# A change to a kernel

A Trainium2 kernel in raw Bass. Each change is traced through the code before it is run; then its result is given, and at the end why.

## The inputs

From the reference program:

~~~python
D_MODEL = 1024
BATCH = 1
SEQ = 256
DEPTH = 1
DEC_BATCH = 1
DEC_SEQ = 2048
PAST_LEN = 128
GRID_W = 64
EPS = 1e-6
N_HEADS = 8
N_KV_HEADS = 2
HEAD_DIM = 64
D_ATTN = N_HEADS * HEAD_DIM
D_KV = N_KV_HEADS * HEAD_DIM
Q_BLOCK = 128
ROPE_THETA = 10000.0
SSM_HEADS = 8
SSM_HEAD_DIM = 64
D_SSM = SSM_HEADS * SSM_HEAD_DIM
SSM_STATE = 64
SSM_GROUPS = 2
CONV_K = 5
CHUNK = 128
D_XBC = D_SSM + 2 * SSM_GROUPS * SSM_STATE
D_MIX = D_ATTN + D_SSM
D_IN_PROJ = D_ATTN + 2 * D_KV + D_SSM + D_XBC + 2 * SSM_HEADS
N_EGROUPS = 4
EXPERTS_PER_GROUP = 8
N_EXPERTS = N_EGROUPS * EXPERTS_PER_GROUP
TOP_K = 2
D_EXPERT = 512
MOE_BLOCK = 128
N_MOD = 6
kernel_name = "hymba_axial_gqa_bissd_hmoe_encoder"
~~~

The reference program's inputs, by name, type and shape:

~~~text
x_prompt: float32 [1, 256, 1024]
x_sample: float32 [1, 2048, 1024]
c_prompt: float32 [1, 1024]
c_sample: float32 [1, 1024]
w_ada: float32 [1, 1024, 6144]
b_ada: float32 [1, 6144]
norm1_g: float32 [1, 1024]
w_in: float32 [1, 1024, 2064]
q_norm_g: float32 [1, 64]
k_norm_g: float32 [1, 64]
attn_out_g: float32 [1, 512]
conv_w: float32 [1, 5, 1, 768]
conv_b: float32 [1, 768]
a_log: float32 [1, 2, 8]
dt_bias: float32 [1, 2, 8]
d_skip: float32 [1, 8]
ssm_norm_g: float32 [1, 512]
w_out: float32 [1, 1024, 1024]
norm2_g: float32 [1, 1024]
w_rg: float32 [1, 1024, 4]
b_rg: float32 [1, 4]
w_re: float32 [1, 4, 1024, 8]
b_re: float32 [1, 4, 8]
w1: float32 [1, 32, 1024, 512]
w3: float32 [1, 32, 1024, 512]
w2: float32 [1, 32, 512, 1024]
final_g: float32 [1024]
~~~

## The kernel

This version passes the check below. Parts that the changes do not touch are left out, as marked.

~~~python
import itertools
import math
from contextlib import ExitStack
import numpy as np
import concourse.bass as bass
from concourse import mybir
F32 = mybir.dt.float32
I32 = mybir.dt.int32
F32R = mybir.dt.float32r
ALU = mybir.AluOpType
ACT = mybir.ActivationFunctionType
AX = mybir.AxisListType
P = 128
D = 1024
KC = D // P
S_PROMPT, S_SAMPLE = 256, 2048
T = S_PROMPT + S_SAMPLE
NT = T // P
NT0 = S_PROMPT // P
ST = 256
NST = T // ST
HD = 64
NH, NKV = 8, 2
# ... lines 24 to 26 left out
SSM_H, SSM_G, SSM_N = 8, 2, 64
D_SSM = 512
D_XBC = D_SSM + 2 * SSM_G * SSM_N
XC = D_XBC // P
# ... lines 31 to 42 left out
MOD_FIRST, MOD_LAST, MOD_PART = 2 * D, 5 * D, 512
MOD_SIDE = 3
TABLE_BLOCKS = MAX_BLOCKS + 4
def wait(eng, sem, value):
    if not (isinstance(value, int) and value <= 0):
        eng.wait_ge(sem, value)
def wait_alone(eng, sem, value, passed):
    if isinstance(value, int):
        wait(eng, sem, value)
    else:
        eng.wait_ge(sem, value)
        eng.sem_inc(passed, 1)
class Tally:
    def __init__(self, eng, sem):
        self.eng, self.sem, self.base, self.n = eng, sem, 0, 0
# ... lines 58 to 65 left out
    def at(self, base):
        self.base, self.n = base, 0
def rows_of(vector, n, length, offset=0):
    return bass.AP(tensor=vector.tensor, offset=offset, ap=[[0, n], [1, length]])
# ... lines 70 to 73 left out
def setup_phase(nc, I, S, R):
    ctx = ExitStack()
    with ctx:
        def sb(name, shape, dt=F32):
            return ctx.enter_context(nc.sbuf_tensor(name, shape, dt))
        def sem(name):
            return ctx.enter_context(nc.semaphore(name))
        NV = 16 + 8 + 8 + TAPS * XC + XC + 4 + 4
        HALF, SIDES = MOD_PART // 2, 2
# ... lines 83 to 89 left out
        ps_m = ctx.enter_context(nc.psum_tensor("ps_mod", [P, 2, 512], F32))
# ... lines 91 to 104 left out
        def _(sp):
            at = 0
# ... lines 107 to 149 left out
                    last = nc.tensor.transpose(ps_x[:, j, k, :], xhat[:, j, k * P:(k + 1) * P], S["ident"][:, :])
# ... lines 151 to 167 left out
            nc.tensor.transpose(ps_c[:, 0:NV], rows[:, :], S["ident"][0:NV, 0:NV]).then_inc(cols_ready, 1)
# ... lines 169 to 191 left out
            nc.vector.tensor_copy(S["cols"][:, :], ps_c[:, 0:NV]).then_inc(cols_done, 1)
# ... lines 193 to 223 left out
def input_phase(nc, I, S, R):
    ctx = ExitStack()
    with ctx:
        def sb(name, shape, dt=F32):
            return ctx.enter_context(nc.sbuf_tensor(name, shape, dt))
        def sem(name):
            return ctx.enter_context(nc.semaphore(name))
# ... lines 231 to 247 left out
        ps_o = ctx.enter_context(nc.psum_tensor("ps_proj", [P, 3, 512], F32))
        consts_in, pool_zero = sem("consts_in"), sem("pool_zero")
# ... lines 250 to 255 left out
        var_ready, rms_ready, qr_ready = sem("head_var_ready"), sem("head_rms_ready"), sem("qr_ready")
# ... lines 257 to 263 left out
        def _(sp):
            def load_x(s):
                for j in range(2):
                    wait_alone(sp, xhat_ready, s * 2 - 1 + j, S["passed"])
                    sp.dma_start(x[:, j, :], I["x_sample"][0, bass.ds((s - 1) * ST + j * P, P), :]).then_inc(x_in[j], 16)
# ... lines 269 to 346 left out
        def _(pe):
# ... lines 348 to 352 left out
                    last = nc.tensor.transpose(ps_x[:, k, :], xhat[:, j, k * P:(k + 1) * P], S["ident"][:, :])
                last.then_inc(x_turned, 1)
            def project(p, j, r, parts):
                at = 0
                for c0, n in parts:
                    for k in range(KC):
                        last = nc.tensor.matmul(ps_o[:, r, at:at + n], n1T[:, p, k, j * P:(j + 1) * P], w[:, k, c0:c0 + n],
                                                start=(k == 0), stop=(k == KC - 1))
                    at += n
                last.then_inc(proj[r], 1)
# ... lines 363 to 373 left out
                    last = nc.tensor.transpose(ps_q[0:HD, h, :], qr[:, j, h * HD:(h + 1) * HD], S["ident"][:, :])
# ... lines 375 to 377 left out
                    last = nc.tensor.transpose(ps_k[0:HD, h, :], qr[:, j, (NH + h) * HD:(NH + h + 1) * HD], S["ident"][:, :])
# ... lines 379 to 408 left out
        def _(dve):
# ... lines 410 to 418 left out
            def heads(s, g, j):
# ... lines 420 to 440 left out
            def keep_qk(s, j):
# ... lines 442 to 444 left out
                nc.vector.tensor_tensor(qTs[HD:P, :, :].bitcast(F32R), ps_q[0:HD, :, :], qTs[0:HD, :, :], ALU.subtract).then_inc(q_staged, 1)
                dve.wait_ge(k_turned, s * 2 + j + 1)
                cols = bass.ds(s * ST + j * P, P)
                nc.vector.tensor_scalar(S["kT1"][0:HD, :, cols], ps_k[0:HD, 0:NKV, :], 1.0, None, ALU.mult)
                split.link(nc.vector.tensor_scalar(S["kT2"][0:HD, :, cols], ps_k[0:HD, 0:NKV, :], 1.0, None, ALU.mult))
                nc.vector.tensor_tensor(S["kT2"][HD:P, :, cols], ps_k[0:HD, 0:NKV, :], S["kT2"][0:HD, :, cols].bitcast(F32),
                                        ALU.subtract).then_inc(k_kept, 1)
# ... lines 452 to 464 left out
            dve.wait_ge(consts_in, 48)
# ... lines 466 to 500 left out
def attention_phase(nc, I, S, R, g):
    first = NT0 * g
    NQ = (NT - NT0) if g else NT0
    KT = NQ
    GQ = NH // NKV
    W = GQ * P
    PART = min(512, KT * P)
    H = KT * P // PART
    NM = NH * H
    HALF = KT // 2
# ... lines 511 to 518 left out
    with ctx:
        def sb(name, shape, dt=F32):
            return ctx.enter_context(nc.sbuf_tensor(f"{name}_{g}", shape, dt))
        def sem(name):
            return ctx.enter_context(nc.semaphore(f"{name}_{g}"))
# ... lines 524 to 542 left out
        ps_m = ctx.enter_context(nc.psum_tensor(f"ps_max_{g}", [P, 2, 512], F32))
        ps_s = ctx.enter_context(nc.psum_tensor(f"ps_scores_{g}", [P, 2, 1024], F32))
        ps_o = ctx.enter_context(nc.psum_tensor(f"ps_attn_{g}", [P, NKV, GQ, P], F32))
# ... lines 546 to 548 left out
        acc_ready, oT_ready, den_ready, o_turned, o_taken = (
            sem(n) for n in ("acc_ready", "oT_ready", "den_ready", "o_turned", "o_taken"))
        fold_ready, ones_ready = sem("fold_ready"), sem("ones_ready")
        block = ctx.enter_context(nc.Block())
        def is_last(t):
            return isinstance(t, int) and t == NQ - 1
        def load_scan(sp):
            for name in ("dt_bias", "a_log", "d_skip"):
                sp.dma_start(S[name][:, :], rows_of(I[name], P, S[name].shape[1])).then_inc(S["ssm_smalls"], 16)
# ... lines 558 to 560 left out
            for c in range(XC):
                for a, b, col in ((0, S_PROMPT, CONV_BASE[0]), (S_PROMPT, T, CONV_BASE[1])):
                    dst = S["cT"][:, a:b] if c == XC - 1 else xb[:, c, a:b]
                    sp.dma_start(dst, rows[:, c, col:col + b - a]).then_inc(S["ssm_in"][c], 16)
# ... lines 565 to 575 left out
        def _(sp):
            def load(dst, t, hi, done):
                rows = slice(0, HD) if hi else slice(HD, P)
                sp.dma_start(dst.bitcast(F32), R["qT"][rows, :, bass.ds((t + first) * P, P)]).then_inc(done, 16)
# ... lines 580 to 592 left out
            for j in range(NJ):
                sp.dma_start(bada[side_rows(j), j // MOD_SIDE, :], rows_of(I["b_ada"], 2, MOD_PART, MOD_FIRST + j * MOD_PART)).then_inc(bada_in, 16)
                k0 = 0 if j else KC // 2
                sp.dma_start(wada[:, j * KC + k0 - KC // 2:(j + 1) * KC - KC // 2, :], wv[:, k0:, mod_cols(MOD_FIRST, j)]).then_inc(ada_in[j // MOD_SIDE], 16)
            for t, p in query_tiles(sp, NQ):
                if not is_last(t):
                    wait_alone(sp, scores, t * NS, S["passed"])
                    load_q(t + 1, 1 - p)
                if not (isinstance(t, int) and t >= NQ - 2):
                    wait_alone(sp, m_scores, (t + 1) * NM, S["passed"])
                    load_for_max(t + 2, p)
                if not (isinstance(t, int) and t == 0):
                    wait_alone(sp, o_taken, t * NKV, S["passed"])
                    sp.dma_start(R["mix"][bass.ds((t + first - 1) * P, P), 0:NH * HD],
                                 ob[:, 1 - p, :, :].rearrange("p h d -> p (h d)")).then_inc(stored[1 - p], 16)
            sp.wait_ge(o_taken, NQ * NKV)
            sp.dma_start(R["mix"][(NQ + first - 1) * P:(NQ + first) * P, 0:NH * HD], ob[:, 1, :, :].rearrange("p h d -> p (h d)")).then_inc(stored[1], 16)
# ... lines 610 to 617 left out
        def _(pe):
# ... lines 619 to 631 left out
                    last = nc.tensor.matmul(ps_m[HD:HD + 1, h // 4, (h % 4) * P:(h % 4 + 1) * P], nm[:, p, h:h + 1], S["ident"][:, :],
                                            start=(h % 4 == 0), stop=(h % 4 == 3), skip_group_check=True)
                last.then_inc(row_ready, 1)
            def score(t, p, n):
# ... lines 636 to 640 left out
                heads = slice(kv * GQ, (kv + 1) * GQ)
                for u in range(2):
                    cols = slice((first + k + u) * P, (first + k + u + 1) * P)
# ... lines 644 to 647 left out
            def weigh(t, p, n):
                kv, k = n // HALF, 2 * (n % HALF)
                if n % HALF == 0:
                    wait(pe, o_taken, t * NKV + kv - 1)
# ... lines 652 to 684 left out
            for n in range(NJ // MOD_SIDE):
# ... lines 686 to 689 left out
                for k in range(KC):
                    for j in range(n * MOD_SIDE, (n + 1) * MOD_SIDE):
                        at = j * KC + k - KC // 2
# ... lines 693 to 696 left out
        def _(act):
            def take_row(t, p):
                act.wait_ge(row_ready, t + 1)
                act.activation(ql[HD:HD + 1, p, :, :], ps_m[HD:HD + 1, :, :].rearrange("p b (h n) -> p (b h) n", n=P), ACT.Copy).then_inc(q_ready, 1)
# ... lines 701 to 707 left out
            def follow(t, p, step):
                if (at := late(t, p, step, D_OT)) and last_of_group(at[2]):
                    kv = at[2] // HALF
                    act.wait_ge(pv_done, at[0] * NS + at[2] + 1)
                    wait(act, o_turned, (at[0] - 1) * NKV + kv + 1)
                    act.activation(oT[:, kv, :, :], ps_o[:, kv, :, :], ACT.Copy).then_inc(oT_ready, 1)
# ... lines 714 to 723 left out
        def _(dve):
            def maximum(t, p, n):
                dve.wait_ge(m_scores, t * NM + n + 1)
                nc.vector.tensor_reduce(mx[:, p, n // H, n % H:n % H + 1], ps_m[:, n % 2, 0:PART], AX.X, ALU.max).then_inc(m_taken, 1)
# ... lines 728 to 731 left out
            def add(t, p, n):
                kv, group, at = n // HALF, t * NKV + n // HALF, n % HALF
# ... lines 734 to 748 left out
            def take(t, p, kv):
                dve.wait_ge(o_turned, t * NKV + kv + 1)
                wait(dve, stored[p], (t - p) * 8)
                nc.vector.reciprocal(den[:, kv, :], ps_o[:, kv, :, HD]).then_inc(den_ready, 1)
                dve.wait_ge(den_ready, t * NKV + kv + 1)
                nc.vector.tensor_tensor(ob[:, p, kv * GQ:(kv + 1) * GQ, :], ps_o[:, kv, :, 0:HD],
                                        den[:, kv, :].rearrange("p (h o) -> p h o", o=1).to_broadcast([P, GQ, HD]), ALU.mult).then_inc(o_taken, 1)
# ... lines 756 to 760 left out
            nc.vector.tensor_tensor(fold[:, :], S["ident"][:, 0:HD], S["ident"][:, HD:P], ALU.add).then_inc(fold_ready, 1)
# ... lines 762 to 779 left out
def ssm_phase(nc, I, S, R):
    ctx = ExitStack()
    H, N2, W = SSM_H, 2 * SSM_H, D_SSM
    GW = W // SSM_G
    HG = SSM_H // SSM_G
    ACS, EA, DT, DTDE, CD, NACS = range(6)
    with ctx:
        def sb(name, shape, dt=F32):
            return ctx.enter_context(nc.sbuf_tensor(name, shape, dt))
        def sem(name):
            return ctx.enter_context(nc.semaphore(name))
        xb = S["x_and_B"][:, :].rearrange("p (c t) -> p c t", c=XC - 1)
        cT, stats, stb, y, masks = S["cT"], S["stats"], S["back_states"], S["y"], S["masks"]
        bias, aneg, dskip = S["dt_bias"], S["a_log"], S["d_skip"]
        work = sb("dt_work", [P, 5, NT, N2])
# ... lines 795 to 797 left out
        sacs = sb("diag_sums", [P, N2, P])
        sm = sb("chunk_stats", [P, 2, 6, N2])
# ... lines 800 to 802 left out
        e = sb("decays", [P, 2, 2, H, P])
# ... lines 804 to 815 left out
        xs_ready, sacs_ready, sm_ready, turned, xt_ready, cbd_ready = (sem(n) for n in ("xs_ready", "sacs_ready", "sm_ready", "turned", "xt_ready", "cbd_ready"))
        bc_ready, e_ready, g_ready, xd_ready, barred_ready = (sem(n) for n in ("bc_ready", "e_ready", "g_ready", "xd_ready", "barred_ready"))
# ... lines 818 to 821 left out
        def _(gp):
            gp.memset(carry[:, :, :], 0.0).then_inc(cleared, 1)
            gp.wait_ge(stats_ready, 1)
            gp.wait_ge(silu_done, XC)
            def split_c(c, p):
                wait_alone(gp, turned, c - 1, S["passed"])
                t = bass.ds(c * P, P)
# ... lines 829 to 838 stand in the diff
                wait_alone(gp, sm_ready, c + 1, S["passed"])
                wait_alone(gp, y_ready, c - 1, S["passed"])
                x3 = xt[:, p, 0:W].rearrange("p (h d) -> p h d", h=H)
                for n, (what, d) in enumerate(((DT, 0), (DT, 1), (DTDE, 0), (DTDE, 1), (None, 0))):
                    f = dskip[:, :] if what is None else sm[:, p, what, d * H:(d + 1) * H]
                    last = nc.gpsimd.tensor_tensor(xd[:, p, n, :].rearrange("p (h d) -> p h d", h=H), x3,
                                                   f.rearrange("p (h o) -> p h o", o=1).to_broadcast([P, H, SSM_N]), ALU.mult)
# ... lines 846 to 857 stand in the diff
            act.wait_ge(smalls, 64)
            own.link(act.activation(aneg[:, :], aneg[:, :], ACT.Exp))
            act.wait_ge(prep_d, 1)
            own.link(act.activation(work[:, 1], work[:, 0], ACT.Abs))
            own.link(act.activation(work[:, 1], work[:, 1], ACT.Exp, scale=-1.0))
# ... lines 863 to 870 left out
            act.activation(stats[:, :, EA, :], stats[:, :, ACS, :], ACT.Exp)
            act.activation(stats[:, :, CD, :], work[:, 4], ACT.Exp)
            own.link(act.activation(work[:, 0], work[:, 1], ACT.Exp))
            act.wait_ge(silu_done, XC)
            def copy_chunk(c, p):
                wait_alone(act, turned, c - 1, S["passed"])
                wait_alone(act, yof_ready, c - 1, S["passed"])
                t = bass.ds(c * P, P)
                act.activation(xs[:, p, :, :], xb[:, :, t], ACT.Copy)
                act.activation(cc[:, p, :], cT[:, t], ACT.Copy).then_inc(xs_ready, 1)
            def rows(c, p):
# ... lines 882 to 885 left out
                act.activation(xt[:, p, 0:W], b_x[:, :], ACT.Copy)
                act.activation(xt[:, p, W:], b_c[:, 0:3 * P], ACT.Copy).then_inc(xt_ready, 1)
            def exps(c, p, d):
                act.wait_ge(sm_ready, c + 1)
                act.wait_ge(bc_ready, c * 2 + d + 1)
                wait(act, yd_ready, c - 1)
                for h in range(H):
                    last = act.activation(e[:, p, d, h, :], b_a[:, h * P:(h + 1) * P], ACT.Exp, bias=sm[:, p, NACS, d * H + h:d * H + h + 1])
                last.then_inc(e_ready, 1)
            def keep_back(c):
                wait_alone(act, st_ready, c + 1, S["passed"])
                for g in range(SSM_G):
                    r = slice(g * SSM_N, (g + 1) * SSM_N)
                    last = act.activation(stb[r, bass.ds(c * -1 + (NT - 1), 1), :], b_s[r, 1, g * GW:(g + 1) * GW].rearrange("p (o n) -> p o n", o=1), ACT.Copy)
# ... lines 900 to 905 left out
            for c, p in query_tiles(act, NT):
                if not (isinstance(c, int) and c == NT - 1):
# ... lines 908 to 910 left out
                    if not (isinstance(c, int) and c == NT - 2):
# ... lines 912 to 916 left out
        def _(pe):
            pe.wait_ge(smalls, 64)
            pe.wait_ge(prep_d, 12)
            nc.tensor.matmul(b_x[:, 0:NT * H], masks[:, 0, :], work[:, 0, :, 0:H], start=True, stop=True).then_inc(sums_ready, 1)
            nc.tensor.matmul(b_c[:, 0:NT * H], masks[:, 1, :], work[:, 0, :, H:N2], start=True, stop=True).then_inc(sums_ready, 1)
            nc.tensor.matmul(b_y[:, 0:NT * N2], masks[:, 2, :], work[:, 0].rearrange("p c h -> p (c h)"), start=True, stop=True).then_inc(sums_ready, 1)
            def turn(c, p):
                pe.wait_ge(xs_ready, c + 1)
                pe.wait_ge(cbd_ready, c + 1)
                wait(pe, xt_ready, c)
                for n in range(4):
                    nc.tensor.transpose(b_x[:, n * P:(n + 1) * P], xs[:, p, n, :], S["ident"][:, :])
# ... lines 929 to 940 stand in the diff
                pe.wait_ge(xd_ready, c + 1)
                wait(pe, carry_ready, c)
                wait(pe, stb_ready, c)
                for d in range(2):
# ... lines 945 to 950 left out
            def inside(c, p, d):
                pe.wait_ge(g_ready, c * 2 + d + 1)
                for h in range(H):
                    last = nc.tensor.matmul(b_y[:, h * SSM_N:(h + 1) * SSM_N], e[:, p, d, h, :], xd[:, p, d, h * SSM_N:(h + 1) * SSM_N],
                                            start=(d == 0 and h == 0), stop=(d == 1 and h == H - 1), skip_group_check=True)
# ... lines 956 to 961 left out
            for c, p in query_tiles(pe, NT):
                more = not (isinstance(c, int) and c == NT - 1)
# ... lines 964 to 973 left out
        def _(dve):
# ... lines 975 to 977 left out
            bc = bias[:, :].rearrange("p (o h) -> p o h", o=1).to_broadcast([P, NT, N2])
# ... lines 979 to 990 left out
            own.link(nc.vector.tensor_tensor(stats[:, :, DT, :], w0, w3, ALU.add))
            nc.vector.tensor_copy(identr[:, :], S["ident"][:, :]).then_inc(barred_ready, 1)
            nc.vector.tensor_scalar(barred[:, :, :], masks[:, 0:2, :], -1.0, 1.0e9, ALU.add, ALU.mult).then_inc(barred_ready, 1)
            nw = aneg[:, :].rearrange("p (o h) -> p o h", o=1).to_broadcast([P, NT, N2])
            own.link(nc.vector.scalar_tensor_tensor(w0, stats[:, :, DT, :], -1.0, nw, ALU.mult, ALU.mult))
            dve.wait_ge(sums_ready, 3)
            nc.vector.tensor_copy(stats[:, :, ACS, 0:H], b_x[:, 0:NT * H].rearrange("p (c h) -> p c h", c=NT))
# ... lines 998 to 1011 left out
            def stage(c, p):
                wait(dve, xd_ready, c - 1)
                wait(dve, e_ready, c * 2 - 2)
                nc.vector.tensor_scalar(sm[:, p], stats[:, bass.ds(c, 1), :, :].rearrange("p o k h -> p (o k) h"), 1.0, None, ALU.mult).then_inc(sm_ready, 1)
# ... lines 1016 to 1021 left out
            def carry_on(c, p):
                dve.wait_ge(st_ready, c + 1)
                wait(dve, yof_ready, c)
                for g in range(SSM_G):
                    r, cols = slice(g * SSM_N, (g + 1) * SSM_N), slice(g * GW, (g + 1) * GW)
# ... lines 1027 to 1030 left out
                for g in range(SSM_G):
                    r, cols = slice(g * SSM_N, (g + 1) * SSM_N), slice(g * GW, (g + 1) * GW)
# ... lines 1033 to 1055 left out
def back_phase(nc, I, S, R):
    ctx = ExitStack()
    H, W = SSM_H, D_SSM
    GW, HG = W // SSM_G, SSM_H // SSM_G
    EA, CD = 1, 4
    SLOTS, PARTS = 4, 3
    with ctx:
        def sb(name, shape, dt=F32):
            return ctx.enter_context(nc.sbuf_tensor(name, shape, dt))
        def sem(name):
            return ctx.enter_context(nc.semaphore(name))
        cT, stats, stb, y = S["cT"], S["stats"], S["back_states"], S["y"]
# ... lines 1068 to 1083 left out
        def _(sp):
# ... lines 1085 to 1088 left out
            sp.dma_start(S["w_out"][:, :, :], I["w_out"].rearrange("l (k p) n -> p (l k) n", p=P)).then_inc(S["w_out_loaded"], 16)
# ... lines 1090 to 1110 left out
        def _(dve):
            for r, g in groups:
                nc.vector.tensor_copy(decay[r, :, :], stats[r, :, CD, H + g * HG:H + (g + 1) * HG]).then_inc(decay_ready, 1)
            dve.wait_ge(decay_ready, SSM_G)
            def decay_into(k):
                wait(dve, carried, k - 1)
                f = decay[:, chunk(k), :].rearrange("p (h o) -> p h o", o=1).to_broadcast([P, HG, SSM_N])
# ... lines 1118 to 1122 left out
            def scale(k):
# ... lines 1124 to 1127 left out
                ea = stats[:, chunk(k), EA, H:2 * H].rearrange("p (g h o) -> p g h o", g=SSM_G, o=1).to_broadcast([P, SSM_G, HG, SSM_N])
# ... lines 1129 to 1156 left out
def output_phase(nc, I, S, R):
    ctx = ExitStack()
    with ctx:
        def sb(name, shape, dt=F32):
            return ctx.enter_context(nc.sbuf_tensor(name, shape, dt))
        def sem(name):
            return ctx.enter_context(nc.semaphore(name))
        NR = NG + NE
        w = S["w_out"]
        wr = sb("router_w", [P, KC, NR])
        br = sb("router_b", [P, NR])
        gate = sb("gate1_rows", [P, 2, D])
# ... lines 1169 to 1190 stand in the diff
        block = ctx.enter_context(nc.Block())
# ... lines 1192 to 1208 stand in the diff
                    sp.dma_start(dst[:, g, :], rows_of(R["mod"], P, D, (g * 6 + k) * D)).then_inc(consts_in, 16)
            with nc.allow_non_contiguous_dma(reason="router weights, a few columns each"):
                sp.dma_start(wr[:, :, 0:NG], I["w_rg"].rearrange("l (k p) n -> p (l k) n", p=P)).then_inc(consts_in, 16)
                for g in range(NG):
                    sp.dma_start(wr[:, :, NG + g * EG:NG + (g + 1) * EG], I["w_re"][0, g].rearrange("(k p) n -> p k n", p=P)).then_inc(consts_in, 16)
            sp.dma_start(br[:, 0:NG], rows_of(I["b_rg"], P, NG)).then_inc(consts_in, 16)
# ... lines 1215 to 1221 stand in the diff
                wait_alone(sp, n2_ready, t + 1, S["passed"])
                sp.dma_start(R["n2"][rows, :], n2[:, p, :]).then_inc(n2_out[p], 16)
            for p in range(2):
                sp.wait_ge(h_out[p], 16 * NT // 2)
                sp.wait_ge(n2_out[p], 16 * NT // 2)
        @block.scalar
        def _(act):
            own = Tally(act, act_own)
            def mix_rms(t, p):
                act.wait_ge(m_in[p], (t - p) * 8 + 16)
                for n, (a, b) in enumerate(SPANS):
                    last = act.activation(junk[:, a:b], m[:, p, a:b], ACT.Square, scale=(b - a) ** -0.5, accum_out=st[:, p, 0, n:n + 1])
                own.link(last)
                act.activation(st[:, p, 1, :], st[:, p, 0, :], ACT.Sqrt, bias=S["eps"][:, :]).then_inc(rms_ready, 1)
            def h_rms(t, p):
                act.wait_ge(h_ready, t + 1)
                own.link(act.activation(junk[:, :], h[:, p, :], ACT.Square, accum_out=hs[:, p, 0:1]))
                act.activation(hs[:, p, 1:2], hs[:, p, 0:1], ACT.Sqrt, scale=1.0 / D, bias=S["eps"][:, :]).then_inc(hs_ready, 1)
# ... lines 1240 to 1250 stand in the diff
            take_n2T(NT - 1, 1)
        @block.tensor
# ... lines 1253 to 1259 stand in the diff
            def turn_n2(t, p):
                pe.wait_ge(n2_ready, t + 1)
                wait(pe, nT_ready, t)
# ... lines 1263 to 1275 stand in the diff
                wait(pe, r_taken, t)
                for k in range(KC):
                    last = nc.tensor.matmul(ps_r[:, 0:NR], n2T[:, p, k, :], wr[:, k, :], start=(k == 0), stop=(k == KC - 1))
                last.then_inc(r_ready, 1)
            pe.wait_ge(consts_in, 16 * 14)
            pe.wait_ge(S["w_out_loaded"], 16)
# ... lines 1282 to 1292 stand in the diff
            route(NT - 2, 0)
            route(NT - 1, 1)
        @block.vector
        def _(dve):
            own = Tally(dve, dve_own)
            def norm_mix(t, p):
# ... lines 1299 to 1310 stand in the diff
                nc.vector.tensor_tensor(h[:, p, :], ps_o[:, :], gate[:, g, :], ALU.mult).then_inc(o_taken, 1)
                dve.wait_ge(o_taken, t + 1)
                dve.wait_ge(x_in[p], (t - p) * 8 + 16)
                nc.vector.tensor_tensor(h[:, p, :], h[:, p, :], x[:, p, :], ALU.add).then_inc(h_ready, 1)
            def norm2(t, p, g):
                dve.wait_ge(hs_ready, t + 1)
                wait(dve, n2_out[p], (t - p) * 8)
                wait(dve, n_turned, t - 1)
                own.link(nc.vector.reciprocal(hs[:, p, 2:3], hs[:, p, 1:2]))
                own.link(nc.vector.scalar_tensor_tensor(n2[:, p, :], h[:, p, :], hs[:, p, 2:3], a2[:, g, :], ALU.mult, ALU.mult))
                nc.vector.tensor_tensor(n2[:, p, :], n2[:, p, :], s2[:, g, :], ALU.add).then_inc(n2_ready, 1)
            def take_logits(t):
# ... lines 1323 to 1341 stand in the diff
            take_logits(NT - 2)
            take_logits(NT - 1)
def load_weights(sp, I, S, e, j, names, done):
    for name in names:
        src = I[name][0, bass.ds(e, 1), :, :].rearrange("o (k p) n -> p (o k) n", p=P)
        n = D if name == "w2" else DE
        dst = S["w2"][:, j, :] if name == "w2" else S["w13"][:, j, ("w1", "w3").index(name), :]
        sp.dma_start(dst.rearrange("p (k n) -> p k n", n=n), src).then_inc(done, 16)
def route_phase(nc, I, S, R):
# ... lines 1351 to 1354 left out
    with ctx:
        def sb(name, shape, dt=F32):
            return ctx.enter_context(nc.sbuf_tensor(name, shape, dt))
        def sem(name):
            return ctx.enter_context(nc.semaphore(name))
# ... lines 1360 to 1391 left out
        def _(sp):
            sp.dma_start(rank_w[:, :], I["const_rank"]).then_inc(loaded, 16)
            sp.dma_start(ones[:, :], I["const_masks"][:, 2, :]).then_inc(loaded, 16)
            sp.dma_start(tables[:, :], rows_of(I["const_tables"], P, 12 + MB)).then_inc(loaded, 16)
            for j in range(NJ):
                cols = mod_cols(MOD_LAST, j)
                sp.dma_start(bada[side_rows(j), :], rows_of(I["b_ada"], 2, MOD_PART, cols.start)).then_inc(ada_in, 16)
                sp.dma_start(wada[:, j], I["w_ada"].rearrange("l (k p) n -> p (l k) n", p=P)[:, :, cols]).then_inc(ada_in, 16)
# ... lines 1400 to 1441 left out
        def _(dve):
# ... lines 1443 to 1456 left out
            V.tensor_tensor(gk[:, 2], lg, over(g1[:, 0, :], NG), ALU.subtract).then_inc(both, 1)
# ... lines 1458 to 1465 left out
            V.tensor_tensor(g1[:, 5, :], g1[:, 2, :], g1[:, 1, :], ALU.subtract).then_inc(both, 1)
# ... lines 1467 to 1544 left out
def expert_phase(nc, I, S, R):
    ctx = ExitStack()
    MB = MAX_BLOCKS
    PIECES, RING, PW = 12, 3, 2048
    UP_END, DOWN_END = (3, 7), (9, 11)
    with ctx:
        def sb(name, shape, dt=F32):
            return ctx.enter_context(nc.sbuf_tensor(name, shape, dt))
        def sem(name):
            return ctx.enter_context(nc.semaphore(name))
# ... lines 1555 to 1562 left out
        wh = sb("weights_rounded", [P, RING, PW], F32R)
        wl = sb("weights_rest", [P, RING, PW], F32R)
# ... lines 1565 to 1593 left out
        def _(sp):
            sp.dma_start(table[:, :, :], R["row_ids"].rearrange("(p b) o -> p b o", p=P)).then_inc(table_in, 16)
            with sp.Fori(1, NE // 2) as i:
                for j in range(2):
                    before = sp.value_load(S["first_block"][0:1, bass.ds(i * 2 + j - 1, 1)], min_val=0, max_val=MB)
                    e = sp.value_load(S["turn_expert"][0:1, bass.ds(i * 2 + j, 1)], min_val=0, max_val=NE - 1)
                    wait_alone(sp, up_split, before + 1, S["passed"])
                    wait_alone(sp, up_in[j], i * 32, S["passed"])
                    load_weights(sp, I, S, e, j, ("w1", "w3"), up_in[j])
                    wait_alone(sp, down_split, before + 1, S["passed"])
                    wait_alone(sp, down_in[j], i * 16, S["passed"])
# ... lines 1605 to 1609 left out
        def _(gp):
            n = pairs(gp)
            def gather(b, j, turn):
                wait_alone(gp, xg_in[j], turn * 16, S["passed"])
                nc.gpsimd.tensor_copy(idx[:, j, :].rearrange("p (a o) -> p a o", a=1), table[:, bass.ds(b, 1), :]).then_inc(idx_ready, 1)
                wait_alone(gp, idx_ready, b + 1, S["passed"])
                wait_alone(gp, turned, b * 2 - 2, S["passed"])
                gp.indirect_dma_start(xg[:, j, :], None, R["n2"], bass.IndirectOffsetOnAxis(ap=idx[:, j, 0:1], axis=0)).then_inc(xg_in[j], 16)
            def scatter(b, j, turn):
                nc.gpsimd.tensor_copy(didx[:, j, :].rearrange("p (a o) -> p a o", a=1), table[:, bass.ds(b, 1), :]).then_inc(didx_ready, 1)
                wait_alone(gp, didx_ready, b + 1, S["passed"])
                wait_alone(gp, y_taken, b * 2 + 4, S["passed"])
# ... lines 1622 to 1636 left out
            for j in range(2):
                wait_alone(gp, xg_in[j], n * 16 + (32 - 16 * j), S["passed"])
# ... lines 1639 to 1646 left out
                    last = nc.tensor.transpose(ps_x[:, k, :], xg[:, j, c0:c0 + P], S["ident"][:, :])
# ... lines 1648 to 1671 left out
                    last = nc.tensor.transpose(ps_h[:, c, :], hb[:, j, c * P:(c + 1) * P], S["ident"][:, :])
# ... lines 1673 to 1707 left out
        def _(act):
# ... lines 1709 to 1711 left out
            def round_weights(i, s, buf):
                if s % PIECES in (0, 4):
                    for j in range(2):
                        wait_alone(act, up_in[j], buf[1 + j] * 32, S["passed"])
                if s % PIECES in (8, 10):
                    for j in range(2):
                        wait_alone(act, down_in[j], buf[1 + j] * 16, S["passed"])
                wait_alone(act, used, i * PIECES + s + 1, S["passed"])
                act.activation(split_piece(wh, s), raw_piece(s, buf[0]), ACT.Copy).then_inc(hi_done, 1)
            def round_x(b, j, r):
                act.wait_ge(turned, b * 2 + r + 1)
                act.activation(xh[:, j, r * 4:r * 4 + 4, :], ps_x[:, :, :], ACT.Copy).then_inc(xh_done, 1)
# ... lines 1724 to 1734 left out
            first = of_block(0)
# ... lines 1736 to 1769 left out
        def _(dve):
# ... lines 1771 to 1791 left out
            first = buffer_of(0)
# ... lines 1793 to 1823 left out
def combine_phase(nc, I, S, R, O):
    ctx = ExitStack()
    RING = 6
    with ctx:
        def sb(name, shape, dt=F32):
            return ctx.enter_context(nc.sbuf_tensor(name, shape, dt))
        def sem(name):
            return ctx.enter_context(nc.semaphore(name))
# ... lines 1832 to 1837 left out
        junk = sb("squares_end", [P, D])
        st = sb("end_stat", [P, 3, 3])
        consts_in = sem("consts_in_c")
        h_in, y_in, stored = ([sem(f"{n}{j}") for j in range(RING)] for n in ("h_in_c", "rows_in", "stored_c"))
        a_ready, summed, gated, res_ready, st_ready, inv_ready, o_ready, act_own = (
# ... lines 1843 to 1849 left out
        def _(sp):
            def load(t):
                wait(sp, gated, t - RING + 1)
                for k in range(2):
                    sp.dma_start(y[:, t % RING, k, :], R["y"][t * P + k * T:(t + 1) * P + k * T, :]).then_inc(y_in[t % RING], 16)
                wait(sp, res_ready, t - RING + 1)
                sp.dma_start(h[:, t % RING, :], R["h"][t * P:(t + 1) * P, :]).then_inc(h_in[t % RING], 16)
# ... lines 1857 to 1862 left out
            for t in range(NT):
# ... lines 1864 to 1866 left out
                dst = O["sample"][0, (t - NT0) * P:(t - NT0 + 1) * P, :] if group(t) else O["prompt"][0, t * P:(t + 1) * P, :]
# ... lines 1868 to 1910 left out
def clear_released(nc):
    numbers = sorted(nc.released_uncleared_semaphores)
    with nc.Block() as block:
        @block.gpsimd
        def _(gp):
            first = previous = numbers[0]
            for n in numbers[1:] + [None]:
                if n != previous + 1:
                    gp.sem_clear(range(first, previous + 1))
                    first = n
                previous = n if n is not None else previous
def program(nc, I, O):
# ... lines 1923 to 1926 left out
    S = {}
    keep = ExitStack()
    with keep:
        def sb(name, shape, dt=F32, stack=keep, side=None):
            S[name] = stack.enter_context(nc.sbuf_tensor(name, shape, dt, side=side))
        S["passed"] = keep.enter_context(nc.semaphore("passed"))
        S["pool_dma"] = {n: keep.enter_context(nc.semaphore(n)) for n in (
            "zero_out", "scattered", "xg_in0", "xg_in1", "y_out0", "y_out1")}
        sb("ident", [P, P])
        sb("eps", [P, 1])
        sb("cols", [P, 16 + 8 + 8 + TAPS * XC + XC + 4 + 4])
# ... lines 1938 to 1963 left out
            sb("x_and_B", [P, (XC - 1) * T], stack=out, side="right")
# ... lines 1965 to 1972 left out
        with out:
            S["w_out"] = S["x_and_B"][:, 0:KC * D].rearrange("p (k n) -> p k n", k=KC)
            S["w_out_loaded"] = out.enter_context(nc.semaphore("w_out_loaded"))
            with scan:
                sb("stats", [P, NT, 6, 2 * SSM_H], stack=scan)
# ... lines 1978 to 2011 left out
def kernel(**inputs):
# ... lines 2013 to 2018 left out
    I = {name: nc.dram_tensor(f"in_{name}", a.shape, mybir.dt.from_np(a.dtype), kind="ExternalInput").ap()
         for name, a in arrays.items()}
    O = {"prompt": nc.dram_tensor("out_prompt", (1, S_PROMPT, D), F32, kind="ExternalOutput").ap(),
         "sample": nc.dram_tensor("out_sample", (1, S_SAMPLE, D), F32, kind="ExternalOutput").ap()}
# ... lines 2023 to 2025 left out
~~~

## The check

Each version is built for the chip and then run in the instruction-level simulator with its race detector on. The run must end, and the outputs must be finite and agree with the reference within bounds. A version can fail by a data race, a semaphore race, a deadlock, NaN or inf, wrong values, a read of memory that it has not written, or a refusal by the build. The simulator fills memory that was never written with NaN and refuses most reads of bytes that still belong to an earlier tile.

## Change 1, to the kernel above

~~~diff
--- before.py
+++ after.py
@@ -829,10 +829,11 @@
                 nc.gpsimd.tensor_tensor(cbd[:, p], cT[:, t].rearrange("p (o n) -> p o n", o=1).to_broadcast([P, SSM_G, P]),
                                         masks[:, 3, 0:SSM_G].rearrange("p (g o) -> p g o", o=1).to_broadcast([P, SSM_G, P]),
                                         ALU.mult).then_inc(cbd_ready, 1)
-            def diag_sums(c, p):
-                wait_alone(gp, bc_ready, c * 2, S["passed"])
-                nc.gpsimd.tensor_tensor(sacs[:, :, :], S["ident"][:, :].rearrange("p (o n) -> p o n", o=1).to_broadcast([P, N2, P]),
-                                        stats[:, bass.ds(c, 1), ACS, :].rearrange("p o h -> p (o h)").rearrange("p (h o) -> p h o", o=1).to_broadcast([P, N2, P]),
+            def diag_sums(c, d):
+                wait_alone(gp, bc_ready, c * 2 + d - 1, S["passed"])
+                heads = slice(d * H, (d + 1) * H)
+                nc.gpsimd.tensor_tensor(sacs[:, heads, :], S["ident"][:, :].rearrange("p (o n) -> p o n", o=1).to_broadcast([P, H, P]),
+                                        stats[:, bass.ds(c, 1), ACS, heads].rearrange("p o h -> p (o h)").rearrange("p (h o) -> p h o", o=1).to_broadcast([P, H, P]),
                                         ALU.mult).then_inc(sacs_ready, 1)
             def scale_x(c, p):
                 wait_alone(gp, xt_ready, c + 1, S["passed"])
@@ -846,12 +847,17 @@
                 last.then_inc(xd_ready, 1)
             split_c(0, 0)
             diag_sums(0, 0)
+            diag_sums(0, 1)
+            split_c(1, 1)
+            diag_sums(1, 0)
             scale_x(0, 0)
             for c, p in query_tiles(gp, NT):
                 if not (isinstance(c, int) and c == NT - 1):
-                    split_c(c + 1, 1 - p)
-                    diag_sums(c + 1, 1 - p)
+                    diag_sums(c + 1, 1)
                     scale_x(c + 1, 1 - p)
+                    if not (isinstance(c, int) and c == NT - 2):
+                        split_c(c + 2, p)
+                        diag_sums(c + 2, 0)
         @block.scalar
         def _(act):
             own = Tally(act, prep_a)
@@ -929,12 +935,13 @@
                 nc.tensor.transpose(b_c[:, 0:P], xs[:, p, 4, :], S["ident"][:, :])
                 nc.tensor.matmul(b_c[:, P:3 * P], xs[:, p, 4, :], cbd[:, p, :, :], start=True, stop=True).then_inc(turned, 1)
             def spread(c, d):
-                pe.wait_ge(sacs_ready, c + 1)
+                pe.wait_ge(sacs_ready, c * 2 + d + 1)
                 wait(pe, e_ready, c * 2 + d)
                 bars = barred[:, d, :].rearrange("p (o n) -> p o n", o=1).to_broadcast([P, 4, P])
                 for n in range(2):
                     nc.tensor.matmul(b_a[:, n * 512:(n + 1) * 512], masks[:, 2, :], sacs[:, d * H + n * 4:d * H + n * 4 + 4, :],
                                      start=True, stop=False)
+                for n in range(2):
                     last = nc.tensor.matmul(b_a[:, n * 512:(n + 1) * 512], identr[:, :], bars, start=False, stop=True)
                 last.then_inc(bc_ready, 1)
             def states(c, p):
@@ -1169,22 +1176,28 @@
         a2 = sb("scale2_rows", [P, 2, D])
         s2 = sb("shift2_rows", [P, 2, D])
         g2 = sb("norm2_row", [P, D])
+        gains = sb("mix_gain_row", [P, D])
         m = sb("mix_rows", [P, 2, D])
         x = sb("residual_rows", [P, 2, D])
-        mT = sb("mix_T", [P, 2, KC, P])
+        mT_first = S["x_and_B"][:, KC * D:KC * D + D].rearrange("p (k n) -> p k n", k=KC)
+        mTh = sb("mix_T_rounded", [P, 2, KC, P], F32R)
+        mTl = sb("mix_T_rest", [P, 2, KC, P], F32R)
+        wh = sb("w_out_rounded", [P, KC, D], F32R)
+        wl = sb("w_out_rest", [P, KC, D], F32R)
         h = sb("h_rows", [P, 2, D])
         n2 = sb("n2_rows", [P, 2, D])
         n2T = sb("n2_T", [P, 2, KC, P])
-        junk = sb("squares_out", [P, D])
+        junk = S["x_and_B"][:, KC * D + D:KC * D + 2 * D]
         st = sb("mix_stat", [P, 2, 3, 3])
         hs = sb("h_stat", [P, 2, 3])
         ps_m = ctx.enter_context(nc.psum_tensor("ps_mixT", [P, KC, P], F32))
         ps_n = ctx.enter_context(nc.psum_tensor("ps_n2T", [P, KC, P], F32))
         ps_o = ctx.enter_context(nc.psum_tensor("ps_out", [P, D], F32))
         ps_r = ctx.enter_context(nc.psum_tensor("ps_router", [P, 512], F32))
-        consts_in = sem("consts_in_o")
+        consts_in, gains_in = sem("consts_in_o"), sem("mix_gain_in")
         m_in, x_in, h_out, n2_out = ([sem(f"{n}{j}") for j in range(2)] for n in ("m_in", "res_in", "h_out", "n2_out"))
-        rms_ready, mn_ready, m_turned, mT_ready, o_ready, o_taken = (sem(n) for n in ("mix_rms_ready", "mn_ready", "m_turned", "mT_ready", "o_ready", "o_taken_o"))
+        rms_ready, mn_ready, m_turned, o_ready, o_taken = (sem(n) for n in ("mix_rms_ready", "mn_ready", "m_turned", "o_ready", "o_taken_o"))
+        mTh_ready, mTl_ready, wh_ready, wl_ready = (sem(n) for n in ("mT_rounded_ready", "mT_rest_ready", "w_out_rounded_ready", "w_out_rest_ready"))
         h_ready, hs_ready, n2_ready, n_turned, nT_ready, r_ready, r_taken = (
             sem(n) for n in ("h_ready", "hs_ready", "n2_ready", "n_turned", "nT_ready", "r_ready", "r_taken"))
         act_own, dve_own = sem("act_own_o"), sem("dve_own_o")
@@ -1192,17 +1205,24 @@
         SPANS = ((0, 512), (512, 768), (768, 1024))
         def is_last(t):
             return isinstance(t, int) and t == NT - 1
+        def before_last(t):
+            return isinstance(t, int) and t >= NT - 2
         def group(t):
             return 0 if isinstance(t, int) and t < NT0 else 1
         @block.sync
         def _(sp):
-            def load(t, p):
-                wait_alone(sp, mn_ready, t - 1, S["passed"])
+            def load_mix(t, p):
+                wait_alone(sp, m_turned, t - 1, S["passed"])
                 sp.dma_start(m[:, p, :], R["mix"][bass.ds(t * P, P), :]).then_inc(m_in[p], 16)
+            def load_x(t, p):
                 wait_alone(sp, h_ready, t - 1, S["passed"])
                 src = I["x_sample"][0, bass.ds((t - NT0) * P, P), :] if group(t) else I["x_prompt"][0, t * P:(t + 1) * P, :]
                 sp.dma_start(x[:, p, :], src).then_inc(x_in[p], 16)
-            load(0, 0)
+            load_mix(0, 0)
+            for name, at in (("attn_out_g", 0), ("ssm_norm_g", 512)):
+                sp.dma_start(gains[:, at:at + 512], rows_of(I[name], P, 512)).then_inc(gains_in, 16)
+            load_mix(1, 1)
+            load_x(0, 0)
             sp.dma_start(g2[:, :], rows_of(I["norm2_g"], P, D)).then_inc(consts_in, 16)
             for g in range(2):
                 for dst, k in ((gate, 2), (s2, 3), (a2, 4)):
@@ -1215,7 +1235,9 @@
             sp.dma_start(br[:, NG:NR], rows_of(I["b_re"], P, NE)).then_inc(consts_in, 16)
             for t, p in query_tiles(sp, NT):
                 if not is_last(t):
-                    load(t + 1, 1 - p)
+                    load_x(t + 1, 1 - p)
+                if not before_last(t):
+                    load_mix(t + 2, p)
                 rows = bass.ds(t * P, P)
                 wait_alone(sp, h_ready, t + 1, S["passed"])
                 sp.dma_start(R["h"][rows, :], h[:, p, :]).then_inc(h_out[p], 16)
@@ -1240,11 +1262,23 @@
             def take_n2T(t, p):
                 act.wait_ge(n_turned, t + 1)
                 act.activation(n2T[:, p], ps_n[:, :, :], ACT.Copy).then_inc(nT_ready, 1)
+            def round_mT(t, p):
+                act.wait_ge(m_turned, t + 1)
+                wait(act, o_ready, t - 1)
+                dst = mT_first[:, :, :] if isinstance(t, int) and t == 0 else mTh[:, p]
+                act.activation(dst, ps_m[:, :, :], ACT.Copy).then_inc(mTh_ready, 1)
             mix_rms(0, 0)
+            mix_rms(1, 1)
+            round_mT(0, 0)
+            act.wait_ge(S["w_out_loaded"], 16)
+            for k in range(KC):
+                act.activation(wh[:, k, :], w[:, k, :], ACT.Copy).then_inc(wh_ready, 1)
             for t, p in query_tiles(act, NT):
-                own.at(1 + t * 2)
+                own.at(2 + t * 2)
                 if not is_last(t):
-                    mix_rms(t + 1, 1 - p)
+                    round_mT(t + 1, 1 - p)
+                if not before_last(t):
+                    mix_rms(t + 2, p)
                 if not (isinstance(t, int) and t == 0):
                     take_n2T(t - 1, 1 - p)
                 h_rms(t, p)
@@ -1253,7 +1287,8 @@
         def _(pe):
             def turn_mix(t, p):
                 pe.wait_ge(mn_ready, t + 1)
-                wait(pe, mT_ready, t)
+                wait(pe, mTh_ready, t)
+                wait(pe, mTl_ready, t - 1)
                 for k in range(KC):
                     last = nc.tensor.transpose(ps_m[:, k, :], m[:, p, k * P:(k + 1) * P], S["ident"][:, :])
                 last.then_inc(m_turned, 1)
@@ -1263,13 +1298,26 @@
                 for k in range(KC):
                     last = nc.tensor.transpose(ps_n[:, k, :], n2[:, p, k * P:(k + 1) * P], S["ident"][:, :])
                 last.then_inc(n_turned, 1)
+            def project_first():
+                pe.wait_ge(mTh_ready, 1)
+                for n in range(2):
+                    for k in range(KC):
+                        last = nc.tensor.matmul(ps_o[:, n * 512:(n + 1) * 512], mT_first[:, k, :], w[:, k, n * 512:(n + 1) * 512],
+                                                start=(k == 0), stop=(k == KC - 1))
+                last.then_inc(o_ready, 1)
             def project(t, p):
-                pe.wait_ge(mT_ready, t + 1)
+                pe.wait_ge(mTh_ready, t + 1)
+                pe.wait_ge(mTl_ready, t)
+                if isinstance(t, int) and t == 1:
+                    pe.wait_ge(wh_ready, KC)
+                    pe.wait_ge(wl_ready, KC)
                 wait(pe, o_taken, t)
                 for n in range(2):
                     for k in range(KC):
-                        last = nc.tensor.matmul(ps_o[:, n * 512:(n + 1) * 512], mT[:, p, k, :], w[:, k, n * 512:(n + 1) * 512],
-                                                start=(k == 0), stop=(k == KC - 1))
+                        cols = slice(n * 512, (n + 1) * 512)
+                        nc.tensor.matmul(ps_o[:, cols], mTh[:, p, k, :], wh[:, k, cols], start=(k == 0), stop=False)
+                        nc.tensor.matmul(ps_o[:, cols], mTh[:, p, k, :], wl[:, k, cols], start=False, stop=False)
+                        last = nc.tensor.matmul(ps_o[:, cols], mTl[:, p, k, :], wh[:, k, cols], start=False, stop=(k == KC - 1))
                 last.then_inc(o_ready, 1)
             def route(t, p):
                 pe.wait_ge(nT_ready, t + 1)
@@ -1282,11 +1330,14 @@
             turn_mix(0, 0)
             for t, p in query_tiles(pe, NT):
                 first = isinstance(t, int) and t == 0
-                project(t, p)
+                if not is_last(t):
+                    turn_mix(t + 1, 1 - p)
+                if first:
+                    project_first()
+                else:
+                    project(t, p)
                 if not first:
                     turn_n2(t - 1, 1 - p)
-                if not is_last(t):
-                    turn_mix(t + 1, 1 - p)
                 if not (isinstance(t, int) and t < 2):
                     route(t - 2, p)
             turn_n2(NT - 1, 1)
@@ -1299,12 +1350,11 @@
                 dve.wait_ge(rms_ready, t + 1)
                 own.link(nc.vector.reciprocal(st[:, p, 2, :], st[:, p, 1, :]))
                 for n, (a, b) in enumerate(SPANS):
-                    last = nc.vector.tensor_scalar(m[:, p, a:b], m[:, p, a:b], st[:, p, 2, n:n + 1], None, ALU.mult)
+                    last = nc.vector.scalar_tensor_tensor(m[:, p, a:b], m[:, p, a:b], st[:, p, 2, n:n + 1], gains[:, a:b], ALU.mult, ALU.mult)
                 last.then_inc(mn_ready, 1)
-            def gain_mix(t, p):
-                dve.wait_ge(m_turned, t + 1)
-                gains = S["cols"][:, 68:76].rearrange("p (k o) -> p k o", o=1).to_broadcast([P, KC, P])
-                nc.vector.tensor_tensor(mT[:, p], ps_m[:, :, :], gains, ALU.mult).then_inc(mT_ready, 1)
+            def rest_mT(t, p):
+                dve.wait_ge(mTh_ready, t + 1)
+                nc.vector.tensor_tensor(mTl[:, p], ps_m[:, :, :], mTh[:, p].bitcast(F32), ALU.subtract).then_inc(mTl_ready, 1)
             def residual(t, p, g):
                 dve.wait_ge(o_ready, t + 1)
                 wait(dve, h_out[p], (t - p) * 8)
@@ -1323,19 +1373,24 @@
                 dve.wait_ge(r_ready, t + 1)
                 nc.vector.tensor_tensor(S["logits"][:, bass.ds(t, 1), :], ps_r[:, 0:NR].rearrange("p (o n) -> p o n", o=1),
                                         br[:, :].rearrange("p (o n) -> p o n", o=1), ALU.add).then_inc(r_taken, 1)
+            dve.wait_ge(gains_in, 32)
+            norm_mix(0, 0)
+            norm_mix(1, 1)
             dve.wait_ge(consts_in, 16 * 14)
             for g in range(2):
                 last = nc.vector.scalar_tensor_tensor(a2[:, g, :], a2[:, g, :], 1.0, g2[:, :], ALU.add, ALU.mult)
             own.link(last)
-            norm_mix(0, 0)
-            gain_mix(0, 0)
             for t, p in query_tiles(dve, NT):
-                own.at(2 + t * 3)
+                own.at(3 + t * 3)
                 if not is_last(t):
-                    norm_mix(t + 1, 1 - p)
+                    rest_mT(t + 1, 1 - p)
+                if not before_last(t):
+                    norm_mix(t + 2, p)
+                if isinstance(t, int) and t == 0:
+                    for k in range(KC):
+                        dve.wait_ge(wh_ready, k + 1)
+                        nc.vector.tensor_tensor(wl[:, k, :], w[:, k, :], wh[:, k, :].bitcast(F32), ALU.subtract).then_inc(wl_ready, 1)
                 residual(t, p, group(t))
-                if not is_last(t):
-                    gain_mix(t + 1, 1 - p)
                 if not (isinstance(t, int) and t < 2):
                     take_logits(t - 2)
                 norm2(t, p, group(t))
~~~

### Trace

1. Hunks in order.
- ssm gpsimd: `diag_sums(c, d)` writes half of `sacs`, and `sacs_ready` rises twice per chunk. The prologue and loop run one half-step ahead, with `split_c(c + 2, p)`.
- ssm PE: `spread` waits on the new `sacs_ready` count, and its matmuls on the two banks of `b_a` are regrouped.
- output allocations: `gains`, `mTh`, `mTl`, `wh` and `wl` are added. `mT_first` and `junk` become views of `x_and_B`. New semaphores appear.
- output sync: `load_mix` runs two tiles ahead, `load_x` one.
- output scalar: `round_mT` and the rounding of `wh` are added, `mix_rms` runs two ahead, and the base is `own.at(2 + t * 2)`.
- output PE: `turn_mix` runs first, then `project_first`, or `project` with three F32R products.
- output vector: gains go into `norm_mix`, `rest_mT` and `wl` are new, and the base is `own.at(3 + t * 3)`.

2. Does `diag_sums` overwrite `sacs` early? It waits `bc_ready >= c*2 + d - 1`. The reader `spread(c-1, d)` makes the count 2(c-1)+d+1 = 2c+d-1. The values match. The order of calls is (0,0), (0,1), (1,0), (1,1), (2,0), so `sacs_ready >= c*2 + d + 1` names the right half.

3. Can the ssm prologue hang? `diag_sums(1, 0)` needs `bc_ready >= 1`, from `spread(0, 0)`. That needs `sacs_ready >= 1`, already given, and `e_ready >= 0`. `split_c(1, 1)` needs `turned >= 0`. In a middle trip c=5, `split_c(7, 1)` waits `turned >= 6`, which is `turn(5)`, the last user of `cbd[:, 1]`. `diag_sums(7, 0)` waits `bc_ready >= 13`, from `spread(6, 0)`, whose half was issued on the trip before. The PE loop order is left out, but no printed line closes a cycle. At c=16 the `c == NT - 2` guard drops chunk 18, so nothing reads past the end.

4. Does the regrouped `spread` break accumulation? Each n covers 512 fp32, one bank. Two open groups sit in two banks, and `first_mm` clears only its own bank. The sums survive.

5. Views: `x_and_B` has 5*2304 = 11520 floats. `w` takes 0 to 8192, `mT_first` 8192 to 9216, `junk` 9216 to 10240. They are disjoint and inside. `mT_first` is written by `round_mT(0, 0)` before `project_first` reads it after `mTh_ready >= 1`. `junk` is only written here.

6. Space: the printed tensors of this phase are gate, a2, s2 24 KiB; g2, gains 8; m, x 16; mTh, mTl 16; wh, wl 64; h, n2, n2T 24; about 1.3 for the router. That is about 153.3 KiB, plus 45 KiB for `x_and_B`, giving 198.3. Persistent tensors are partly left out, so the total cannot be formed; 208 KiB is the usable size in the Trainium skill's SBUF page. No refusal follows from this.

7. `ps_m` hand-over: `turn_mix(t)` waits `mTh_ready >= t` and `mTl_ready >= t - 1`. `rest_mT` starts at tile 1, so after `rest_mT(t-1)` the count is t-1. Vector reads `ps_m` only after `mTh_ready >= t + 1`, so the Scalar read is over. The PSUM page's rule against two engines in one bank holds here.

8. `mTh[:, p]` reuse: `round_mT(t)` waits `o_ready >= t - 1`, given by `project(t-2)`. `rest_mT(t)` inherits that through `mTh_ready`. `project(1)` waits for 8 of `wh_ready` and 8 of `wl_ready`. `wh` and `wl` are written as F32R, and the residues are taken with `.bitcast(F32)`. The three products keep the result close to fp32. `project_first` uses plain fp32 for both operands.

9. `m` reuse: `load_mix(t)` waits `m_turned >= t - 1`, after the transposes of tile t-2, which follow its norm. `m_in[p]` at tile t is (t-p)*8+16: tile 2 waits 32, the second load. Gains are guarded by `gains_in >= 32`, two DMAs of 16. The old `cols[:, 68:76]` gains and the new rows both put attention at 0 and ssm at 512.

10. Do the tally bases match the number of links? On Scalar, `mix_rms` has one `own.link`, `h_rms` one. Before the loop: 2. Trip 0 base 2, trip 1 base 4: two links per trip hold while `mix_rms(t + 2)` is issued. It is skipped at t=16 and t=17 (`before_last`, NT=18). Trips 0 to 15 add 32, so the count entering t=16 is 34, and its base is 2+32 = 34, equal. Trip 16 links only `h_rms`: 35. Trip 17 sets base 2+34 = 36, while 35 increments exist. Its `h_rms` link makes the count 36, and the link expects 37.

11. Does `link` really wait? Its body is left out. The next activation reads `hs[:, p, 0:1]` just written, with no other wait, and `at(base)` exists to give the absolute value, so a wait on base plus n is what the code needs. With that, Scalar waits for 37 with no further increment of `act_own`.

12. Was the old count sound? Before: 1 link, two per trip, and the skip fell only on t=17. Base 1+34 = 35 equalled 1+17*2. The skip one trip earlier is what breaks it.

13. Vector the same way: before the loop `norm_mix` twice and `a2` once, 3 links. Trips 0 to 15 add 3 each (one `norm_mix`, two in `norm2`): 51. Trip 16 adds only 2: 53. Trip 17 base is 3+51 = 54. The first link of `norm2(17)` reaches 54 and expects 55. It would stall too, although it first needs `hs_ready >= 18`, which Scalar never gives.

14. Could t=16 reach the body as a register value instead? `query_tiles` is left out, but attention's `t >= NQ - 2` guard relies on an integer there. The tile 17 trip takes `own.at` with an integer in any case, since `is_last` depends on it.

15. Weighing: the ssm part and the output hand-overs close. The tally is short by one at the last tile on every schedule. Scalar stops in `h_rms(17)`, `hs_ready` stays at 17, Vector never makes `n2_ready` 18, and PE and sync wait behind it. The forecast is a hang; the remaining doubt is the unseen body of `link`.

Verdict before the run: it deadlocks (chance of passing: 6 in 100).

### Result

The version deadlocked.

~~~text
DeadlockException: Deadlock detected!
simulate(): machine quiescent with 7 timeline(s) still parked — deadlock:
  The program has branches, so an instruction said to be still to come may never run.
  Core 0: ACT is stuck at I-7948 (Activation, kernel.py:1261): act_own_o (Sem147) is 36 and must be >= 37. Everything found on this core that adds to it has run; ACT I-7946 (Activation, kernel.py:1260) is the last in program order.
  Core 0: PE is stuck at I-8401 (EventSemaphore, just before kernel.py:1299): n2_ready (Sem152) is 17 and must be >= 18. DVE I-8637 (TensorTensor, kernel.py:1371) would add 1, but comes 3 instructions after I-8632, where DVE is stuck.
  Core 0: PL is stuck at I-8655 (EventSemaphore, just before kernel.py:1467): barrier_Pool_Activation_PE_DVE_SP_gather (Sem96) is 0 and must be >= 4. ACT I-8646 (Drain, just before kernel.py:1479) would add 1, but comes 3 instructions after I-7948, where ACT is stuck; 15 more instructions would add to it.
  Core 0: SP is stuck at I-7816 (DMACopy, kernel.py:1245): n2_ready (Sem152) is 17 and must be >= 18. DVE I-8637 (TensorTensor, kernel.py:1371) would add 1, but comes 3 instructions after I-8632, where DVE is stuck.
  Core 0: DVE is stuck at I-8632 (EventSemaphore, just before kernel.py:1369): hs_ready (Sem153) is 17 and must be >= 18. ACT I-7948 (Activation, kernel.py:1261) would add 1, but ACT is stuck at it.
~~~

## Trying a fix

Steps 10 and 13 found it. The message's 36 against 37 on `act_own_o` is the link of `h_rms(17)` on base `2 + 17 * 2`. On Vector, `own.at(3 + t * 3)` is likewise one high. The last trip needs bases 35 and 53, since trip 16 skips a link.

~~~diff
--- before.py
+++ after.py
@@ -1275,5 +1275,5 @@
                 act.activation(wh[:, k, :], w[:, k, :], ACT.Copy).then_inc(wh_ready, 1)
             for t, p in query_tiles(act, NT):
-                own.at(2 + t * 2)
+                own.at(1 + t * 2 if is_last(t) else 2 + t * 2)
                 if not is_last(t):
                     round_mT(t + 1, 1 - p)
@@ -1382,5 +1382,5 @@
             own.link(last)
             for t, p in query_tiles(dve, NT):
-                own.at(3 + t * 3)
+                own.at(2 + t * 3 if is_last(t) else 3 + t * 3)
                 if not is_last(t):
                     rest_mT(t + 1, 1 - p)
~~~

Scalar then waits for 36 in `h_rms(17)`, which its own link supplies, and Vector for 54 and 55 in `norm2(17)`. Earlier trips keep their bases, and nothing printed links after the loop. The patch adds no memory. The stalled run had reached tile 17 without a reported race. What remains is a fault hidden in the later phases, or output values outside the bounds after the three F32R products. Both look unlikely. Chance of passing: 90 in 100.

The patched version passed the check.

The pass confirms the bases 35 and 53 in the simulator, and with them that nothing behind tile 17 fails; the patched version was not run on a chip. The patch cures the fault, adds no order and gives up no overlap. No run tested the Vector line alone, so its need rests on the recount.

## Why change 1 failed

The rule is that a wait for at least a count needs that many increments, so an absolute base may count only links that the engine has made before that base is set, in the code before the loop and in earlier trips. It comes from the code and the message. Before the change the only skipped link was in the last trip, after the last `own.at`, so no later base counted it.

A chip would hang too (not run): the Trainium skill's page on debugging hangs lists unsatisfiable semaphore waits as a cause.

The trace in hindsight. The forecast was right, and for the right cause. Step 10 decided it, and its arithmetic holds; so does that of step 13.

The first result settles step 11's doubt about the unseen body of `link` and step 14's about `query_tiles` giving an integer at t=16: the count reached in trip 17 means that trip 16 skipped its `mix_rms`. Step 3 rested on a left-out PE loop and step 9 on the left-out layout of `cols`; the patched version, which keeps both parts of the change, supports them in the simulator only. The Vector shortfall of step 13 was never reached in a run of its own, and the patched version mends it together with Scalar's.

To carry over. When a change adds, moves or skips a linked step, as a deeper software pipeline does when its guard skips the step one trip earlier, recount the increments made before each trip against the absolute base that the trip sets, on every engine that keeps such a tally.
